# A change to a kernel

A Trainium2 kernel in raw Bass. Each change is traced through the code before it is run; then its result is given, and at the end why.

## The inputs

From the reference program:

~~~python
D_MODEL = 1024
BATCH = 1
SEQ = 256
DEPTH = 1
DEC_BATCH = 8
DEC_SEQ = 4
PAST_LEN = 2048
PAGE_SIZE = 128
D_MIX = D_MODEL
GLA_WIDTH = D_MIX // 2
GLA_HEADS = 4
GLA_DV = GLA_WIDTH // GLA_HEADS
GLA_KDIM = GLA_WIDTH // 2
GLA_DK = GLA_KDIM // GLA_HEADS
GLA_LOWRANK = 16
GLA_NORMALIZER = 16.0
HGRN_WIDTH = D_MIX - GLA_WIDTH
HGRN_EXPAND = 128
HGRN_HEADS = HGRN_WIDTH // HGRN_EXPAND
HGRN_DK = HGRN_EXPAND
HGRN_FDIM = HGRN_HEADS * HGRN_DK
HGRN_DV = HGRN_WIDTH // HGRN_HEADS
D_IN = 2 * GLA_KDIM + 2 * GLA_WIDTH + GLA_LOWRANK + 2 * HGRN_FDIM + 2 * HGRN_WIDTH
CHUNK = 64
N_EXPERTS = 32
TOP_K = 4
D_FF = D_MODEL
SWIGLU_LIMIT = 7.0
SWIGLU_ALPHA = 1.702
MOE_BLOCK = 128
PLE_DIM = 256
EPS = 1e-6
kernel_name = 'hymba_gla_hgrn2_moe_ple_step'
_drawn_inputs = setup_inputs
def setup_inputs(seed: int = 0) -> dict:
    key = jax.random.key(seed)
    ks = jax.random.split(key, 25)
    f32 = jnp.float32
    def nrm(k, shape, scale):
        return jax.random.normal(k, shape, f32) * scale
    return {
        'x_prompt': nrm(ks[0], (BATCH, SEQ, D_MODEL), 1.0),
        'x_sample': nrm(ks[1], (DEC_BATCH, DEC_SEQ, D_MODEL), 1.0),
        'p_prompt': nrm(ks[2], (DEPTH, BATCH, SEQ, PLE_DIM), 1.0),
        'p_sample': nrm(ks[3], (DEPTH, DEC_BATCH, DEC_SEQ, PLE_DIM), 1.0),
        'state_gla': nrm(ks[4], (DEPTH, DEC_BATCH, GLA_HEADS, GLA_DK, GLA_DV), 0.5),
        'state_hgrn': nrm(ks[5], (DEPTH, DEC_BATCH, HGRN_HEADS, HGRN_DK, HGRN_DV), 0.5),
        'g_mix': 1.0 + nrm(ks[6], (DEPTH, D_MODEL), 0.1),
        'w_in': nrm(ks[7], (DEPTH, D_MODEL, D_IN), D_MODEL ** -0.5),
        'w_gk2': nrm(ks[8], (DEPTH, GLA_LOWRANK, GLA_KDIM), GLA_LOWRANK ** -0.5),
        'b_gk2': nrm(ks[9], (DEPTH, GLA_KDIM), 0.1),
        'gn_gla': 1.0 + nrm(ks[10], (DEPTH, GLA_DV), 0.1),
        'lb_logits': nrm(ks[11], (DEPTH + 1, HGRN_FDIM), 0.1),
        'gn_hgrn': 1.0 + nrm(ks[12], (DEPTH, HGRN_DV), 0.1),
        'w_out': nrm(ks[13], (DEPTH, D_MIX, D_MODEL), D_MIX ** -0.5),
        'g_ffn': 1.0 + nrm(ks[14], (DEPTH, D_MODEL), 0.1),
        'w_router': nrm(ks[15], (DEPTH, D_MODEL, N_EXPERTS), D_MODEL ** -0.5),
        'b_router': nrm(ks[16], (DEPTH, N_EXPERTS), 0.01),
        'w_gu': nrm(ks[17], (DEPTH, N_EXPERTS, D_MODEL, 2 * D_FF), D_MODEL ** -0.5),
        'b_gu': nrm(ks[18], (DEPTH, N_EXPERTS, 2 * D_FF), 0.02),
        'w_dn': nrm(ks[19], (DEPTH, N_EXPERTS, D_FF, D_MODEL), D_FF ** -0.5),
        'b_dn': nrm(ks[20], (DEPTH, N_EXPERTS, D_MODEL), 0.02),
        'g_ple': 1.0 + nrm(ks[21], (DEPTH, D_MODEL), 0.1),
        'w_ple_gate': nrm(ks[22], (DEPTH, D_MODEL, D_MODEL), D_MODEL ** -0.5),
        'w_ple_proj': nrm(ks[23], (DEPTH, PLE_DIM, D_MODEL), PLE_DIM ** -0.5),
        'g_final': 1.0 + nrm(ks[24], (D_MODEL,), 0.1),
    }
def setup_inputs(seed=0):
    import zlib
    import numpy as np
    out = dict(_drawn_inputs(seed))
    spreads = {}
    factors = {'b_gu': 6.013, 'b_dn': 6.925, 'g_ple': 3.56}
    for name, (base, spread) in spreads.items():
        noise = np.random.default_rng([zlib.crc32(name.encode()), seed]).standard_normal(out[name].shape)
        drawn = base * np.exp(spread * noise) if base else spread * noise
        out[name] = __import__('jax').numpy.asarray(drawn.astype(out[name].dtype))
    for name, factor in factors.items():
        out[name] = (out[name] * factor).astype(out[name].dtype)
    return out
~~~

## The kernel

This version passes the check below. Parts that the changes do not touch are left out, as marked.

~~~python
from contextlib import ExitStack
import concourse.bass as bass
from concourse import mybir
F32 = mybir.dt.float32
I32 = mybir.dt.int32
U32 = mybir.dt.uint32
ALU = mybir.AluOpType
ACT = mybir.ActivationFunctionType
AX_X = mybir.AxisListType.X
P = 128
BANK = 512
EPS = 1e-6
# ... lines 13 to 18 left out
    def __init__(self, eng, sem, base=0):
        self.eng, self.sem, self.base, self.n = eng, sem, base, 0
    def add(self, ins):
        self.n += 1
        ins.then_inc(self.sem, 1)
    def wait(self):
        self.eng.wait_ge(self.sem, self.base + self.n)
def build(nc, io, out):
    D = io["x_prompt"].shape[2]
    L = io["x_prompt"].shape[1]
    SB, SL = io["x_sample"].shape[:2]
    S = SB * SL
    T = L + S
    E = io["w_router"].shape[2]
    FF = io["w_dn"].shape[2]
# ... lines 34 to 37 left out
    KD = D // P
    KF = FF // P
    TT = L // P
    NT = TT + 1
# ... lines 42 to 49 left out
    tiles = [(t * P, P) for t in range(TT)] + [(L, S)]
    G = 4
# ... lines 52 to 64 left out
    GU_UNITS, DN_UNITS = KD // 2, 2
    UNITS = GU_UNITS + DN_UNITS
    ROWS_GU, ROWS_DN = D // P // GU_UNITS, FF // P // DN_UNITS
    UCOLS = ROWS_GU * 2 * FF
    UHALF = UCOLS // 2
    assert UCOLS == ROWS_DN * D and ROWS_GU == 2 and ROWS_DN == 4 and UHALF == 2 * FF
    with ExitStack() as ctx:
        def sb(name, shape, dt=F32):
            return ctx.enter_context(nc.sbuf_tensor(name, shape, dt))
        def sem(name):
            return ctx.enter_context(nc.semaphore(name))
# ... lines 76 to 122 left out
        tok = sb("tok", [P, NT, D])
        hT = sb("hT", [P, KD, T])
        aT = sb("aT", [P, KD, T])
        acc = sb("acc", [P, KD, T])
# ... lines 127 to 148 left out
        squares = tok[:].rearrange("p t d -> p (t d)")[:, 0:KD * T].rearrange("p (c t) -> p c t", t=T)
        pgt = blk[:, 0:2 * T].rearrange("p (i t) -> p i t", t=T)
        fin = blk[:, 2 * T:(2 + KD) * T].rearrange("p (c t) -> p c t", t=T)
# ... lines 152 to 154 left out
        rcol = sb("rcol", [P, NT])
        rinv = sb("rinv", [P, T])
        lnbuf = sb("lnbuf", [P, T])
        ident = sb("ident", [P, P])
        ones = sb("ones", [P, P])
# ... lines 160 to 167 left out
        eps = sb("eps", [P, 1])
        NV = 4 * KD + PAIRS + 2 * HH + 2
        vec_rows = front_only(P)[0:NV]
        vecT = sb("vecT", [P, NV])
        V_MIX, V_FFN, V_PLE, V_FIN, V_BGK = 0, KD, 2 * KD, 3 * KD, 4 * KD
# ... lines 173 to 207 left out
        ps = ctx.enter_context(nc.psum_tensor("ps", [P, 8, BANK], F32))
# ... lines 209 to 227 left out
        sq_ready = sem("sq_ready")
        ss_ready = sem("ss_ready")
        act_link = sem("act_link")
        rinv_ready = sem("rinv_ready")
# ... lines 232 to 280 left out
        rc_done = sem("rc_done")
# ... lines 282 to 286 left out
        pg_scaled = sem("pg_scaled")
        h3_ready = sem("h3_ready")
        fin_ready = sem("fin_ready")
# ... lines 290 to 331 left out
        ov_hT_copied = sem("ov_hT_copied")
        ov_y_done = sem("ov_y_done")
        ov_y_copied = sem("ov_y_copied")
        ov_st_done = sem("ov_st_done")
        ov_st_copied = sem("ov_st_copied")
        ov_cb_done = sem("ov_cb_done")
# ... lines 338 to 344 stand in the diff
        LATE = LOOP_G * G
        Z_BANK = (0, 0, 0, 4, 0)
        SQ0 = 2
        SQ_LAST = SQ0 + KD + KD // 2
        SUM_BANK = (7, 0, 7)
        P_BANK = (0, 1, 5, 0, 1, 0, 1, 0)
# ... lines 351 to 357 left out
        XG_BANK = (2, 3, 6, 7)
        PAIRS_E = E // 2
        BIAS_PAIR = PAIRS_E // 2
        HALF_Q = QUAD // 2
        def u_place(k, half):
            return (4, 6, 2)[k % 3] + half
        def gathered(g, j):
# ... lines 365 to 370 stand in the diff
            if c < GU_UNITS:
                n = ROWS_GU * P
                return io["w_gu"][0, e, c * n:(c + 1) * n, :].rearrange("(p k) n -> p (k n)", k=ROWS_GU)
            c, n = c - GU_UNITS, ROWS_DN * P
            return io["w_dn"][0, e, c * n:(c + 1) * n, :].rearrange("(p k) n -> p (k n)", k=ROWS_DN)
# ... lines 376 to 378 left out
        slots.append((s0[:].rearrange("p i b v -> p (i b v)"), acc[:].rearrange("p c t -> p (c t)")[:, 0:UHALF]))
# ... lines 380 to 392 left out
        nth = {ec: u for u, ec in enumerate(ORDER)}
        def used(e, c):
            return nth[e, c] + 1
        slot_of, before, turn = [], [], []
# ... lines 397 to 404 left out
        last_use = {i: u for u, i in enumerate(slot_of)}
        pg_slots = [slots[i][k] for i in sorted(range(UNITS), key=lambda i: last_use[i])[0:2] for k in range(2)]
# ... lines 407 to 418 left out
        def overflow_blocks(eng, most, body, after=None):
# ... lines 420 to 441 left out
        def _(sp):
            cols = [(io["w_in"], c0 + j * P) for c0 in group_cols for j in range(G)]
            cols += [(io["w_out"], j * P) for j in range(WSLOTS)]
            def load_cols(i):
                w, c0 = cols[i]
# ... lines 447 to 456 left out
            sp.dma_start(tok[:, 0, :], io["x_prompt"][0, 0:P, :]).then_inc(x0_loaded, 16)
# ... lines 458 to 518 left out
            def load_ple(c):
                sp.dma_start(pg_slots[c].rearrange("p (c n) -> p c n", c=2),
# ... lines 521 to 530 left out
                sp.wait_ge(ov_sel, n * 2 + 1)
                for c in range(UNITS):
                    sp.dma_start(places[c], unit_src(e, c)).then_inc(u_loaded[c], 16)
            def reload_ple(n):
                sp.wait_ge(ov_added, n * KD)
                for c in range(KD // 2):
# ... lines 537 to 549 stand in the diff
        def _(pool):
            lk = Links(pool, pool_link)
            lk.add(pool.memset(ident[:], 0.0))
            lk.add(pool.memset(ones[:], 1.0))
            lk.wait()
            pool.affine_select(out=ident[:], in_=ident[:], compare_op=ALU.not_equal, fill=1.0, base=0,
                               pattern=[[-1, P]], channel_multiplier=1).then_inc(consts_ready, 1)
            pool.affine_select(out=upper[:], in_=ones[:], compare_op=ALU.is_gt, fill=0.0, base=0,
# ... lines 558 to 563 left out
            lk.add(pool.memset(eps[:], EPS))
            lk.add(pool.iota(iota_i, pattern=[[1, BLOCKS * SLOTS]], base=1, channel_multiplier=0))
            lk.wait()
            for q in range(P // E):
                half = q // 2
                pool.dma_start(bgu[q * E:(q + 1) * E, :].rearrange("e (b f) -> e b f", b=2),
                               io["b_gu"][0].rearrange("e (b f) -> e b f", b=2)[:, :, half * BANK:(half + 1) * BANK]) \
# ... lines 571 to 577 left out
            lk.add(pool.affine_select(out=maskf[0:32, P:P + 32], in_=ones[0:32, 0:32], compare_op=ALU.is_ge, fill=0.0,
# ... lines 579 to 588 left out
            for j in range(4):
                pool.dma_start(smask[j * S:(j + 1) * S, :], seqmask[:]).then_inc(smask_loaded, 16)
            pool.tensor_copy(maski[:], maskf).then_inc(consts_ready, 1)
            pool.wait_ge(consts_ready, 6)
            for j in range(1, 4):
                pool.dma_start(maski[j * S:(j + 1) * S, P:P + S], maski[0:S, P:P + S]).then_inc(smask_loaded, 16)
# ... lines 595 to 608 left out
            pool.wait_ge(ss_ready, 2)
            pool.memset(tok[32:64, TT, :], 0.0).then_inc(tok_zeroed, 1)
            pool.wait_ge(tok_zeroed, 1)
            pool.memset(tok[64:P, TT, :], 0.0).then_inc(tok_zeroed, 1)
        @block.scalar
        def _(act):
            lk = Links(act, act_link)
            act.dma_start(tok[:, 1, :], io["x_prompt"][0, P:2 * P, :]).then_inc(x_loaded, 16)
            act.dma_start(tok[0:S, TT, :], io["x_sample"].rearrange("b l d -> (b l) d")).then_inc(x_loaded, 16)
            load_vec_rows(act, VEC_PARTS[4:])
            for c in range(KD):
                act.wait_ge(xg0_ready, c + 1)
                act.copy(hT[:, c, :], ps[:, c, 0:T]).then_inc(xT_copied, 1)
# ... lines 622 to 627 left out
            def inv_rms(k):
                if k != 1:
                    act.preload_act_table_set("natural_log_exp_and_others")
                act.wait_ge(ss_ready, k + 1)
                to, src = (slice(0, E), slice(E, 2 * E)) if k == 1 else (slice(0, P), slice(0, P))
                lk.add(act.activation(lnbuf[to], ps[src, SUM_BANK[k], 0:T], ACT.Ln, bias=eps[src, 0:1], scale=1.0 / D))
                lk.wait()
                act.activation(rinv[to], lnbuf[to], ACT.Exp, scale=-0.5).then_inc(rinv_ready, 1)
            act.wait_ge(xT_copied, KD)
            for c in (0, 4):
                act.activation(squares[:, c:c + 4, :], hT[:, c:c + 4, :], ACT.Square).then_inc(sq_ready, 1)
# ... lines 639 to 641 left out
            act.dma_start(p_tok[0:S, TT, :], io["p_sample"][0].rearrange("b l d -> (b l) d")).then_inc(ple_loaded, 16)
# ... lines 643 to 646 left out
            act.activation(lbt[:, 1:3], lbt[:, 1:3], ACT.Exp).then_inc(lb_exp, 1)
# ... lines 648 to 650 left out
            lk.add(act.activation(gs[:, 2], gs[:, 1], ACT.Exp, scale=-1.0))
            lk.wait()
            act.activation(gs[:, 2], gs[:, 2], ACT.Ln, bias=ones[:, 0:1], scale=1.0).then_inc(gs_exp, 1)
# ... lines 654 to 661 left out
            act.activation(e_q[:, 2:6, :], z[:, Z_Q2:Z_Q2 + G, :], ACT.Sigmoid).then_inc(sig_ready, 1)
            act.activation(e_k[:, 2:6, :], z[:, Z_F2:Z_F2 + G, :], ACT.Sigmoid).then_inc(sig_ready, 1)
            act.wait_ge(forget_ready, 1)
            act.activation(lam[:, PAIRS:KU, :], lam[:, PAIRS:KU, :], ACT.Ln).then_inc(lnf_ready, 1)
            act.wait_ge(cum_ready, 1)
            act.activation(e_b, cum, ACT.Exp).then_inc(e_ready, 1)
            act.wait_ge(d1_ready, 1)
            act.activation(e_q, lam, ACT.Exp).then_inc(e_ready, 1)
            act.activation(e_k, lam, ACT.Exp, scale=-1.0).then_inc(e_ready, 1)
            copy_groups(3, 4)
            act.wait_ge(d3_ready, 1)
            act.activation(e_end, lam, ACT.Exp).then_inc(e_ready, 1)
            copy_groups(4, 5)
            act.wait_ge(z_copied, LATE)
            act.activation(acc[:, 0:G, :], z[:, Z_I2:Z_I2 + G, :], ACT.Sigmoid).then_inc(sig_ready, 1)
            def copy_late(i, bank):
                act.wait_ge(z_done, LATE + i + 1)
                act.copy(z[:, LATE + i, :], ps[:, bank, 0:T]).then_inc(z_copied, 1)
# ... lines 680 to 683 left out
            act.activation(acc[:, 0:G, :], z[:, Z_G1:Z_G1 + G, :], ACT.Sigmoid).then_inc(sig_ready, 1)
            def heads_rinv(i):
# ... lines 686 to 688 left out
                lk.add(act.activation(a, ps[:, O_SUMS[i]:O_SUMS[i] + 4, 0:T], ACT.Ln, bias=eps[:, 0:1], scale=1.0 / P))
                lk.wait()
                act.activation(a, a, ACT.Exp, scale=-0.5).then_inc(orinv_ready, 1)
            def copy_heads(*heads):
                for h in heads:
                    act.wait_ge(o_done, h + 1)
                    act.copy(o_raw[:, h, :], ps[:, O_BANK[h], 0:T]).then_inc(o_copied, 1)
                    act.activation(osq[:, h, :], ps[:, O_BANK[h], 0:T], ACT.Square).then_inc(osq_ready, 1)
# ... lines 697 to 703 left out
            act.activation(z[:, Z_G2:Z_G2 + G, :], z[:, Z_G2:Z_G2 + G, :], ACT.Sigmoid).then_inc(sig_ready, 1)
            heads_rinv(HEADS // 4 - 1)
            for c in range(KD):
                act.wait_ge(h_ready, c + 1)
                act.activation(squares[:, c, :], hT[:, c, :], ACT.Square).then_inc(sq_ready, 1)
            inv_rms(1)
            act.wait_ge(rc_done, 1)
            act.copy(rcol[:, 0:TT], ps[:, 0, 0:TT * P:P]).then_inc(rc_copied, 1)
            act.copy(rcol[0:S, TT:NT], ps[0:S, 0, TT * P:TT * P + 1]).then_inc(rc_copied, 1)
            act.wait_ge(rc_copied, 2)
            for t, (t0, n) in enumerate(tiles):
                act.wait_ge(xn_done, t + 1)
                act.activation(tok[0:n, t, :].rearrange("n (j k p) -> n j k p", k=ROWS_GU, p=P),
                               ps[0:n, XN_BANK[t]:XN_BANK[t] + 2, :].rearrange("p b n -> p (b n)")
                               .rearrange("n (j p k) -> n j k p", k=ROWS_GU, p=P), ACT.Copy,
                               scale=rcol[0:n, t:t + 1]).then_inc(xn_copied, 1)
                if t == 0:
                    act.wait_ge(pk_ready, 1)
                    act.activation(pk[:], pk[:], ACT.Exp).then_inc(pk_exp, 1)
            def copy_gathered(g, j):
                act.wait_ge(xg_done, gathered(g, j))
                n = HALF_Q if g == 0 else QUAD
                bank = XG_BANK[j] if g == 0 else 2
                act.copy(xsT[g % 2][:, 2 * j:2 * j + 2, 0:n, :], ps[:, bank, 0:2 * n * SLOTS].rearrange("p (c x s) -> p c x s", c=2, x=n)) \
# ... lines 728 to 732 left out
            def copy_rows(e):
                act.wait_ge(u_used, used(e, UNITS - 1))
                to = y2[e // 2 % 2][(e % 2) * SLOTS:(e % 2 + 1) * SLOTS]
                if e < E - 1:
                    for half in range(2):
                        act.copy(to[:, half * BANK:(half + 1) * BANK], ps[half * SLOTS:(half + 1) * SLOTS, 5, :]).then_inc(yr_copied, 1)
                else:
                    for n0 in (0, BANK // 2):
                        act.copy(to[:, n0:n0 + BANK // 2], ps[0:SLOTS, ROW_BANK[e], n0:n0 + BANK // 2]).then_inc(yr_copied, 1)
            for j in range(QUAD):
                copy_gathered(0, j)
            def copy_pp(e):
                if PP0 <= e < PP0 + KD:
                    act.wait_ge(pp_done, e - PP0 + 1)
                    act.copy(acc[:, e - PP0, :], ps[:, 4, 0:T]).then_inc(pp_copied, 1)
            for e in range(E):
                act.wait_ge(gate_ready, e + 1)
                act.activation(sbuf, gbuf, ACT.Sigmoid, scale=SWIGLU_ALPHA).then_inc(sigm_ready, 1)
# ... lines 751 to 781 left out
            def extra_block(n, e, j):
# ... lines 783 to 787 left out
                act.activation(sbuf, gbuf, ACT.Sigmoid, scale=SWIGLU_ALPHA).then_inc(ov_sig, 1)
# ... lines 789 to 792 left out
                act.wait_ge(ov_y_done, n + 1)
                act.copy(yrow, ps[:, 5, :]).then_inc(ov_y_copied, 1)
                act.wait_ge(ov_added, n * KD + KD)
            def closing():
                for c in range(KD // 2):
                    act.wait_ge(rows_added, CB_ALL + c + 1)
# ... lines 799 to 825 stand in the diff
            with act.If(most > SLOTS):
                overflow_blocks(act, most, extra_block)
                lk.n = links
                closing()
        @block.tensor
        def _(pe):
            def mm(o, lhsT, rhs, start, stop):
                return pe.matmul(o, lhsT, rhs, start=start, stop=stop, skip_group_check=True)
            def unit(h):
                return h // 2 if h < GH else h - GH + PAIRS
            def dk(i):
                return slice(i * GK, (i + 1) * GK)
            pe.wait_ge(consts_ready, 1)
            def keep_busy(bank, n):
                for i in range(n):
                    mm(ps[:, bank, BANK - P:BANK], ident[:], ident[:], True, True)
            keep_busy(KD - 1, 9)
            pe.wait_ge(x0_loaded, 16)
            def turn_x(c, t):
                t0, n = tiles[t]
                return pe.transpose(ps[:, c, t0:t0 + n], tok[0:n, t, c * P:(c + 1) * P], ident[0:n, 0:n])
# ... lines 847 to 859 left out
            def project_chunk(j, a, base=0):
                for c in range(KD):
                    if a is acc and j == 0:
                        pe.wait_ge(xg0_ready, c + 1)
                    ins = mm(ps[:, base + j, 0:T], wst[:, j, c, :], a[:, c, :], c == 0, c == KD - 1)
                ins.then_inc(z_done, 1)
            for j in range(G):
                pe.wait_ge(w_loaded[j], 16)
                pe.wait_ge(xT_copied, j + 1)
                project_chunk(j, acc)
                if j == 1:
                    pe.wait_ge(consts_ready, 2)
                    pe.wait_ge(sq_summed, 1)
                    mm(ps[:, SUM_BANK[0], 0:T], ones[:], squares[:, 0, :], True, True).then_inc(ss_ready, 1)
                if j == G - 2:
                    pe.wait_ge(r1w_loaded, 16 * 5)
                    pe.wait_ge(norm_ready, KD)
                    pe.wait_ge(rinv_ready, 1)
                    for c in range(KD):
                        q = slice((c % 4) * 32, (c % 4 + 1) * 32)
                        ins = mm(ps[q, 7, 0:T], r1w[:, c, :], aT[:, c, :], c < 4, c >= 4)
                    ins.then_inc(r1_done, 1)
            pe.wait_ge(r1_copied, 1)
            for u in range(PAIRS):
                ins = mm(ps[:, 5 + u, 0:T], gk2[:, u * P:(u + 1) * P], r1T[:], True, True)
            ins.then_inc(gs_done, 1)
            for g in range(1, LOOP_G):
                for j in range(G):
# ... lines 888 to 892 left out
                    project_chunk(j, aT, Z_BANK[g])
# ... lines 894 to 896 left out
            for c in range(PLE // P):
                for t, (t0, n) in enumerate(tiles):
                    ins = pe.transpose(ps[:, 6 + c, t0:t0 + n], p_tok[0:n, t, c * P:(c + 1) * P], ident[0:n, 0:n])
            ins.then_inc(pT_done, 1)
            def late_product(i, bank, c):
                if c == 0:
                    pe.wait_ge(w_loaded[i % G], 16 * (LOOP_G + i // G + 1))
                ins = mm(ps[:, bank, 0:T], wst[:, i % G, c, :], aT[:, c, :], c == 0, c == KD - 1)
                if c == KD - 1:
                    ins.then_inc(z_done, 1)
            def project_late(i, bank):
                for c in range(KD):
                    late_product(i, bank, c)
# ... lines 910 to 915 left out
            for i in range(2):
                for j in range(4):
                    ins = mm(ps[j * S:(j + 1) * S, 4, i * P:(i + 1) * P], e_end[:, unit(4 * i + j), L:T], ident[:], True, True)
# ... lines 919 to 928 left out
            for i in range(2):
                for j in range(4):
                    ins = mm(ps[j * S:(j + 1) * S, 4, i * P:(i + 1) * P], z[:, Z_V + 4 * i + j, L:T], ident[:], True, True)
# ... lines 932 to 934 left out
            for u in range(PAIRS):
                for t in range(TT):
                    for i in range(2):
                        mm(ps[:, 2 * u + i, t * P:(t + 1) * P], e_k[dk(i), u, t * P:(t + 1) * P],
                           qr_pad[dk(i), u, i, t * P:(t + 1) * P], True, True)
                for i in range(2):
                    r = slice((2 * u + i) * S, (2 * u + i + 1) * S)
                    mm(ps[r, 2 * u + i, L:T], e_k[dk(i), u, L:T], qr_pad[dk(i), u, i, L:T], True, True).then_inc(att_done, 1)
            for h in range(GH, HEADS):
                b, u = h % 4, unit(h)
                pe.wait_ge(att_masked, h - 3)
                for t in range(TT):
                    mm(ps[:, b, t * P:(t + 1) * P], e_k[:, u, t * P:(t + 1) * P], e_q[:, u, t * P:(t + 1) * P], True, True)
                r = slice((h % 4) * S, (h % 4 + 1) * S)
                mm(ps[r, b, L:T], e_k[:, u, L:T], e_q[:, u, L:T], True, True).then_inc(att_done, 1)
# ... lines 950 to 993 left out
            def head_samples(h):
                mm(ps[:, O_BANK[h], L:T], smp[:, h // 4, :], ident[:, (h % 4) * S:(h % 4 + 1) * S], False, True).then_inc(o_done, 1)
# ... lines 996 to 1001 left out
            def head_sums(i):
                for h in range(4 * i, 4 * i + 4):
                    pe.wait_ge(osq_ready, h + 1)
                    pe.wait_ge(o_copied, h + 1)
                    mm(ps[:, O_SUMS[i] + h % 4, 0:T], ones[:], osq[:, h, :], True, True).then_inc(oss_ready, 1)
# ... lines 1007 to 1049 left out
            def stream_chunk(c):
                pe.wait_ge(sq_ready, SQ0 + c + 1)
                pe.wait_ge(xg_ready, c + 1)
                ins = mm(ps[E:2 * E, SUM_BANK[1], 0:T], ones[:, 0:E], squares[:, c, :], c == 0, c == KD - 1)
                if c == KD - 1:
                    ins.then_inc(ss_ready, 1)
# ... lines 1056 to 1070 left out
            def rows_chunk(c, t):
                t0, n = tiles[t]
# ... lines 1073 to 1100 left out
            pe.wait_ge(rinv_ready, 2)
            for t, (t0, n) in enumerate(tiles):
                ins = pe.transpose(ps[0:n, 0, t * P:t * P + E], rinv[0:E, t0:t0 + n], ident[0:E, 0:E])
            ins.then_inc(rc_done, 1)
# ... lines 1105 to 1133 left out
            def gather_chunk(g, c):
# ... lines 1135 to 1142 left out
                bank = XG_BANK[j] if g == 0 else 2
# ... lines 1144 to 1187 left out
            def gate_up(e, c):
# ... lines 1189 to 1196 left out
                for b in range(2):
                    w, w0 = weights(e, c // ROWS_GU, c % ROWS_GU), b * FF
# ... lines 1199 to 1211 left out
            def down(e):
# ... lines 1213 to 1218 left out
                for c in range(DN_UNITS):
                    wait_weights(pe, e, GU_UNITS + c)
                    for k in range(ROWS_DN):
# ... lines 1222 to 1224 left out
                        w, w0 = weights(e, GU_UNITS + c, k // 2), (k % 2) * D
                        ins = halves(ROW_BANK[e], rows[:, x0:x0 + SLOTS], w[:, w0:w0 + BANK], w[:, w0 + BANK:w0 + D],
# ... lines 1227 to 1230 left out
                    if c == 0 and PP0 <= e < PP0 + KD:
# ... lines 1232 to 1234 left out
                        for k in range(PLE // P):
                            ins = mm(ps[:, 4, 0:T], w_pp[:, k, i * P:(i + 1) * P], pT[:, k, :], k == 0, k == PLE // P - 1)
# ... lines 1237 to 1239 left out
            for e in range(E):
# ... lines 1241 to 1248 left out
                if e == 0:
                    pe.wait_ge(gate_done, 1)
                    for t, (t0, n) in enumerate(tiles):
                        ins = pe.transpose(ps[0:E, 4, t0:t0 + n], gate_e[0:n, t, :], ident[0:n, 0:n])
# ... lines 1253 to 1275 left out
                if e % 2 == 1:
                    pe.wait_ge(selg_ready, g + 1)
                    pe.wait_ge(hT_copied, e + 1)
                    for t, (t0, m) in enumerate(tiles):
                        ins = pe.transpose(ps[:, 3, t0:t0 + m], selg[0:m, t, j - 1:j + 1, :].rearrange("p a s -> p (a s)"),
# ... lines 1281 to 1284 left out
            def extra_block(n, e, j):
# ... lines 1286 to 1291 left out
                for t, (t0, m) in enumerate(tiles):
                    ins = halves(2, sel[0:m, t, 0, :], tok[0:m, t, 0:D // 2], tok[0:m, t, D // 2:D], t == 0, t == NT - 1)
# ... lines 1294 to 1300 left out
                for c in range(KD):
# ... lines 1302 to 1305 left out
                    for b in range(2):
                        w0 = c * UHALF + b * FF
                        ins = halves(b, xsel[:, x0:x0 + SLOTS], ring[:, w0:w0 + BANK], ring[:, w0 + BANK:w0 + FF], False, c == KD - 1)
# ... lines 1309 to 1315 left out
                for t, (t0, m) in enumerate(tiles):
                    ins = pe.transpose(ps[:, 4, t0:t0 + m], selg[0:m, t, 0:2, :].rearrange("p a s -> p (a s)"), ident[0:m, 0:m])
                ins.then_inc(ov_st_done, 1)
                for c in range(DN_UNITS):
                    j = GU_UNITS + c
                    pe.wait_ge(u_loaded[j], n * 16 + 16 * (turn[last_use[j]] + 1))
                    for k in range(ROWS_DN):
                        x0 = k * P + c * SLOTS
                        w0 = j * UCOLS + k * D
                        ins = halves(5, hidT[:, x0:x0 + SLOTS], ring[:, w0:w0 + BANK], ring[:, w0 + BANK:w0 + D],
# ... lines 1326 to 1329 left out
                for c in range(KD):
                    if c:
                        pe.wait_ge(ov_added, n * KD + c)
                    r = slice((c // (KD // 2)) * SLOTS, (c // (KD // 2) + 1) * SLOTS)
                    x0 = (c % (KD // 2)) * P
                    mm(ps[:, 6, 0:T], yrow[r, x0:x0 + P], selT1[r, :], True, True).then_inc(ov_cb_done, 1)
                pe.wait_ge(ov_added, n * KD + KD)
            def closing(reloads):
# ... lines 1338 to 1340 left out
                pe.wait_ge(rows_added, CB_ALL)
                for c in range(KD):
                    if c == 2:
                        pe.wait_ge(yr_copied, 2 * E)
                    if c == KD // 2:
                        pe.wait_ge(last_copied, 1)
# ... lines 1347 to 1367 stand in the diff
                                pe.wait_ge(w_loaded[k // 2], 16 * (ple_turn[k // 2] + 1 + reloads))
                            pe.wait_ge(xg_ready, KD + k + 1)
                        ins = mm(ps[:, P_BANK[c], 0:T], pg_slots[k // 2][:, (k % 2) * D + c * P:(k % 2) * D + (c + 1) * P], aT[:, k, :], k == 0, k == KD - 1)
                    ins.then_inc(pg_done, 1)
# ... lines 1372 to 1390 stand in the diff
                overflow_blocks(pe, most, extra_block)
                closing(1)
        @block.vector
        def _(dve):
            lk = Links(dve, chain)
            dve.wait_ge(vec_done, 1)
            dve.tensor_copy(vecT[:], ps[:, KD - 1, 0:NV]).then_inc(vec_copied, 1)
            dve.wait_ge(vec_copied, 1)
            for c in range(KD):
                dve.wait_ge(xT_done, c + 1)
                dve.tensor_scalar(acc[:, c, :], ps[:, c, 0:T], vecT[:, V_MIX + c:V_MIX + c + 1], None, ALU.mult).then_inc(xg0_ready, 1)
            dve.wait_ge(sq_ready, 2)
            for n in (4, 2):
                lk.add(dve.tensor_tensor(squares[:, 0:n, :], squares[:, 0:n, :], squares[:, n:2 * n, :], ALU.add))
                lk.wait()
            dve.tensor_tensor(squares[:, 0, :], squares[:, 0, :], squares[:, 1, :], ALU.add).then_inc(sq_summed, 1)
            l0, l1 = vecT[:, V_LB:V_LB + HH], vecT[:, V_LB + HH:V_LB + 2 * HH]
# ... lines 1408 to 1412 left out
            dve.wait_ge(rinv_ready, 1)
            for c in range(KD):
                dve.tensor_tensor(aT[:, c, :], acc[:, c, :], rinv[:], ALU.mult).then_inc(norm_ready, 1)
            for j in range(G):
                dve.wait_ge(z_done, j + 1)
                dve.tensor_tensor(z[:, j, :], ps[:, j, 0:T], rinv[:], ALU.mult).then_inc(z_copied, 1)
            dve.wait_ge(gs_done, 1)
            for u in range(PAIRS):
                lk.add(dve.tensor_scalar(gs[:, 0, u, :], ps[:, 5 + u, 0:T], vecT[:, V_BGK + u:V_BGK + u + 1], None, ALU.add))
# ... lines 1422 to 1465 left out
            for half in range(2):
                r = slice(half * GK, (half + 1) * GK)
# ... lines 1468 to 1480 left out
            for t, (t0, n) in enumerate(tiles):
# ... lines 1482 to 1488 left out
                if t == 0:
# ... lines 1490 to 1492 left out
                    dve.tensor_tensor(i2, i2, acc[:, 0:G, :], ALU.mult).then_inc(v_ready, 1)
            for t in range(TT):
                dve.wait_ge(vt_done, t + 1)
                dve.tensor_copy(tok[:, t, :], ps[:, 2 * t:2 * t + 2, :].rearrange("p b n -> p (b n)")).then_inc(v_copied, 1)
# ... lines 1497 to 1501 left out
            for h in range(HEADS):
# ... lines 1503 to 1505 left out
                r = slice((h % 4) * S, (h % 4 + 1) * S)
                dve.copy_predicated(att[r, h, L:T], maski[r, P:P + S], ps[r, h % 4, L:T]).then_inc(att_masked, 1)
# ... lines 1508 to 1534 left out
            def head_norm(h):
# ... lines 1536 to 1539 left out
                dve.tensor_tensor(acc[:, h, :], o_raw[:, h, :], z[:, Z_G1 + h, :], ALU.mult).then_inc(o_ready, 1)
# ... lines 1541 to 1565 left out
            def seed(e):
                dve.wait_ge(gate_ready, e)
                dve.wait_ge(up_ready, 2 * e - 1)
                for b in range(2):
                    dve.stream_shuffle(ps[:, b, :], bgu[:, b * BANK:(b + 1) * BANK], [e] * 32).then_inc(bias_ready, 1)
# ... lines 1571 to 1575 left out
            for c in range(KD):
                dve.wait_ge(h_done, c + 1)
                dve.tensor_tensor(hT[:, c, :], hT[:, c, :], ps[:, 4 + (c if c < 4 else c % 2), 0:T], ALU.add).then_inc(h_ready, 1)
                dve.wait_ge(h_ready, c + 1)
                dve.tensor_scalar(aT[:, c, :], hT[:, c, :], vecT[:, V_FFN + c:V_FFN + c + 1], None, ALU.mult).then_inc(xg_ready, 1)
# ... lines 1581 to 1615 left out
            for t, (t0, n) in enumerate(tiles):
# ... lines 1617 to 1640 left out
            def add_half(p, half):
# ... lines 1642 to 1645 left out
                a = hT[:, 4 * half + 2:4 * half + 4, :]
                dve.tensor_tensor(a, a, ps[:, CB_BANK[2]:CB_BANK[2] + 2, 0:T], ALU.add).then_inc(rows_added, 1)
                dve.wait_ge(cb_done, k + 2)
                a = hT[:, 4 * half:4 * half + 2, :]
# ... lines 1650 to 1680 left out
            dve.tensor_copy(y2[(PAIRS_E - 1) % 2][SLOTS:P, BANK:D], ps[SLOTS:P, ROW_BANK[E - 1], :]).then_inc(last_copied, 1)
            most = most_rows(dve)
            def extra_block(n, e, j):
# ... lines 1684 to 1692 left out
                for a, b, m in ((0, TT, P), (TT, NT, S)):
# ... lines 1694 to 1705 left out
                for c in range(KD):
                    dve.wait_ge(ov_cb_done, n * KD + (c + 1))
                    dve.tensor_tensor(hT[:, c, :], hT[:, c, :], ps[:, 6, 0:T], ALU.add).then_inc(ov_added, 1)
# ... lines 1709 to 1712 left out
            def closing():
                for m in range(KD // 2):
                    dve.wait_ge(cb_done, CB_ALL + m + 1)
                    a = hT[:, 2 * m:2 * m + 2, :]
# ... lines 1717 to 1719 left out
                    for k in (2 * m, 2 * m + 1):
                        dve.tensor_scalar(aT[:, k, :], hT[:, k, :], vecT[:, V_PLE + k:V_PLE + k + 1], None, ALU.mult) \
                            .then_inc(xg_ready, 1)
                n_sq = SQ0 + KD
                for a, b in ((0, 2), (4, 6)):
                    dve.wait_ge(sq_ready, n_sq + b // 2 + 1)
                    lk.add(dve.tensor_tensor(squares[:, a:a + 2, :], squares[:, a:a + 2, :], squares[:, b:b + 2, :], ALU.add))
                lk.wait()
                lk.add(dve.tensor_tensor(squares[:, 0:2, :], squares[:, 0:2, :], squares[:, 4:6, :], ALU.add))
                lk.wait()
                dve.tensor_tensor(squares[:, 0, :], squares[:, 0, :], squares[:, 1, :], ALU.add).then_inc(sq_summed, 1)
                def finish(c):
                    dve.wait_ge(pg_sig, c + 1)
                    lk.add(dve.tensor_tensor(pgt[:, c % 2], pgt[:, c % 2], acc[:, c, :], ALU.mult))
# ... lines 1734 to 1741 stand in the diff
                    dve.wait_ge(sq_ready, SQ_LAST + c + 1)
                    if c > 1:
# ... lines 1744 to 1761 stand in the diff
            with dve.If(most > SLOTS):
                overflow_blocks(dve, most, extra_block)
                lk.n = links
                closing()
_INS = ["x_prompt", "x_sample", "p_prompt", "p_sample", "state_gla", "state_hgrn", "g_mix", "w_in", "w_gk2", "b_gk2",
        "gn_gla", "lb_logits", "gn_hgrn", "w_out", "g_ffn", "w_router", "b_router", "w_gu", "b_gu", "w_dn", "b_dn",
        "g_ple", "w_ple_gate", "w_ple_proj", "g_final"]
def kernel(**inputs):
# ... lines 1770 to 1774 left out
    for name in _INS:
        a = np.ascontiguousarray(inputs[name])
        arrays[f"in_{name}"] = a
        io[name] = nc.dram_tensor(f"in_{name}", a.shape, mybir.dt.from_np(a.dtype), kind="ExternalInput").ap()
# ... lines 1779 to 1781 left out
    out = [nc.dram_tensor(f"out_{i}", tuple(s), F32, kind="ExternalOutput").ap() for i, s in enumerate(shapes)]
# ... lines 1783 to 1785 left out
~~~

## The check

Each version is built for the chip and then run in the instruction-level simulator with its race detector on. The run must end, and the outputs must be finite and agree with the reference within bounds. A version can fail by a data race, a semaphore race, a deadlock, NaN or inf, wrong values, a read of memory that it has not written, or a refusal by the build. The simulator fills memory that was never written with NaN and refuses most reads of bytes that still belong to an earlier tile.

## Change 1, to the kernel above

~~~diff
--- before.py
+++ after.py
@@ -338,7 +338,8 @@
         ov_added = sem("ov_added")
         pg_done = sem("pg_done")
         pg_sig = sem("pg_sig")
-        out_copied = [sem(f"out_copied{t}") for t in range(NT)]
+        left_copied = sem("left_copied")
+        right_copied = sem("right_copied")
         out_stored = sem("out_stored")
         block = ctx.enter_context(nc.Block())
         LOOP_G = 5
@@ -365,6 +366,9 @@
             return j + 1 if g == 0 else QUAD * g + 2 + j + 1
         def sel_made(g):
             return NT + 1 + g
+        PARTS = (slice(0, P), slice(P, T))
+        PART_BANK = (0, 1)
+        y_rows = [aT[:].rearrange("p c t -> p (c t)")[:, 0:D], tok[:, 1, :], tok[:, TT, :]]
         CB_ALL = (PAIRS_E - 1) * (KD // 2)
         U_ALL = E * UNITS
         def unit_src(e, c):
@@ -537,13 +541,14 @@
                     load_ple(c)
             overflow_blocks(sp, most, load_block, reload_ple)
             def store_half(t, half):
-                sp.wait_ge(out_copied[t], half + 1)
-                sp.dma_start(out[0][0, t * P:(t + 1) * P, half * BANK:(half + 1) * BANK], tok[:, t, half * BANK:(half + 1) * BANK]) \
+                sp.wait_ge((left_copied, right_copied)[half], t + 1)
+                sp.dma_start(out[0][0, t * P:(t + 1) * P, half * BANK:(half + 1) * BANK], y_rows[t][:, half * BANK:(half + 1) * BANK]) \
                     .then_inc(out_stored, 16)
             store_half(0, 0)
+            store_half(0, 1)
             store_half(1, 0)
-            store_half(1, 1)
-            sp.wait_ge(out_copied[TT], 2)
+            sp.wait_ge(left_copied, NT)
+            sp.wait_ge(right_copied, NT)
             sp.dma_start(out[1].rearrange("b l d -> (b l) d"), tok[0:S, TT, :]).then_inc(out_stored, 16)
             sp.wait_ge(out_stored, 16 * 5)
         @block.gpsimd
@@ -799,27 +804,38 @@
                     act.activation(squares[:, 2 * c:2 * c + 2, :], hT[:, 2 * c:2 * c + 2, :], ACT.Square).then_inc(sq_ready, 1)
                 inv_rms(2)
                 act.preload_act_table_set("sigmoid_and_others")
-                for c in range(KD):
+                for c in range(KD - 1):
                     act.wait_ge(pg_scaled, c + 1)
                     act.activation(pgt[:, c % 2], pgt[:, c % 2], ACT.Sigmoid).then_inc(pg_sig, 1)
-                    if c < KD - 1:
-                        act.wait_ge(h3_ready, c + 1)
-                        act.activation(squares[:, c, :], hT[:, c, :], ACT.Square).then_inc(sq_ready, 1)
+                    act.wait_ge(h3_ready, c + 1)
+                    act.activation(squares[:, c, :], hT[:, c, :], ACT.Square).then_inc(sq_ready, 1)
+                for i, cols in enumerate(PARTS):
+                    act.wait_ge(pg_scaled, KD + i)
+                    act.activation(pgt[:, 1, cols], pgt[:, 1, cols], ACT.Sigmoid).then_inc(pg_sig, 1)
                 act.preload_act_table_set("natural_log_exp_and_others")
+                def row_scale(t, bank):
+                    n = tiles[t][1]
+                    lk.add(act.activation(rcol[0:n, t:t + 1], ps[0:n, bank, t:t + 1], ACT.Ln, bias=eps[0:n, 0:1], scale=1.0 / D))
+                def row_exp(t):
+                    n = tiles[t][1]
+                    act.activation(rcol[0:n, t:t + 1], rcol[0:n, t:t + 1], ACT.Exp, scale=-0.5).then_inc(rinv_ready, 1)
                 act.wait_ge(ss_ready, 4)
-                lk.add(act.activation(rcol[:, 0:TT], ps[:, 1, 0:TT], ACT.Ln, bias=eps[:, 0:1], scale=1.0 / D))
-                lk.add(act.activation(rcol[0:S, TT:NT], ps[0:S, 1, TT:NT], ACT.Ln, bias=eps[0:S, 0:1], scale=1.0 / D))
+                row_scale(0, PART_BANK[0])
                 lk.wait()
-                act.activation(rcol[:, 0:TT], rcol[:, 0:TT], ACT.Exp, scale=-0.5).then_inc(rinv_ready, 1)
-                act.activation(rcol[0:S, TT:NT], rcol[0:S, TT:NT], ACT.Exp, scale=-0.5).then_inc(rinv_ready, 1)
-                act.wait_ge(rinv_ready, 5)
-                act.wait_ge(rc_done, 2)
-                for half in range(2):
-                    act.activation(tok[:, 0, half * BANK:(half + 1) * BANK], ps[:, 6 + half, :], ACT.Copy, scale=rcol[:, 0:1]) \
-                        .then_inc(out_copied[0], 1)
-                act.activation(tok[0:S, TT, 0:BANK], ps[0:S, 4, :], ACT.Copy, scale=rcol[0:S, TT:NT]).then_inc(out_copied[TT], 1)
-                act.wait_ge(out_copied[0], 2)
-                act.dma_start(out[0][0, 0:P, BANK:D], tok[:, 0, BANK:D]).then_inc(out_stored, 16)
+                row_exp(0)
+                act.wait_ge(ss_ready, 5)
+                row_scale(1, PART_BANK[1])
+                row_scale(TT, PART_BANK[1])
+                lk.wait()
+                row_exp(1)
+                row_exp(TT)
+                act.wait_ge(rinv_ready, 6)
+                act.wait_ge(rc_done, 3)
+                for t, (t0, n) in enumerate(tiles):
+                    act.activation(y_rows[t][0:n, BANK:D], ps[0:n, (7, 3, 5)[t], :], ACT.Copy, scale=rcol[0:n, t:t + 1]) \
+                        .then_inc(right_copied, 1)
+                act.wait_ge(right_copied, TT)
+                act.dma_start(out[0][0, P:2 * P, BANK:D], tok[:, 1, BANK:D]).then_inc(out_stored, 16)
             links = lk.n
             with act.If(most <= SLOTS):
                 closing()
@@ -1347,21 +1363,29 @@
                     ins = combine(PAIRS_E - 1, c, LAST_BANK[c // 2] + c % 2)
                     if c % 2:
                         ins.then_inc(cb_done, 1)
-                def final_chunk(c):
-                    pe.wait_ge(fin_ready, c + 1)
+                def final_part(c, ts):
+                    pe.wait_ge(fin_ready, KD + 1 if c == KD - 1 and ts[-1] else c + 1)
                     if c == KD // 2:
                         pe.wait_ge(pg_scaled, 3)
-                    for t, (t0, n) in enumerate(tiles):
+                    for t in ts:
+                        t0, n = tiles[t]
                         b = (6, 2)[t] + c // 4 if t < TT else (4, 5)[c // 4]
                         ins = pe.transpose(ps[0:n, b, (c % 4) * P:(c % 4 + 1) * P], fin[:, c, t0:t0 + n], ident[:])
                     return ins
-                def final_sums(c, start, stop):
-                    for t, (t0, n) in enumerate(tiles):
-                        ins = mm(ps[0:n, 1, t:t + 1], squares[:, c, t0:t0 + n], ones[:, 0:1], start and t == 0, stop)
+                def final_sums(part, c, start, stop):
+                    for t in ((0,), (1, TT))[part]:
+                        t0, n = tiles[t]
+                        ins = mm(ps[0:n, PART_BANK[part], t:t + 1], squares[:, c, t0:t0 + n], ones[:, 0:1], start and t < TT, stop)
                     return ins
-                for c in range(KD):
+                def gate_part(i, cols):
+                    pe.wait_ge(pg_scaled, KD - 2 + i)
+                    for k in range(KD):
+                        w0 = (k % 2) * D + (KD - 1) * P
+                        ins = mm(ps[:, PART_BANK[i], cols], pg_slots[k // 2][:, w0:w0 + P], aT[:, k, cols], k == 0, k == KD - 1)
+                    ins.then_inc(pg_done, 1)
+                for c in range(KD - 1):
                     if c >= 2:
-                        pe.wait_ge(pg_scaled, (0, 0, 0, 1, 2, 4, 5, 6)[c])
+                        pe.wait_ge(pg_scaled, (0, 0, 0, 1, 2, 4, 5)[c])
                     for k in range(KD):
                         if c == 0:
                             if k % 2 == 0:
@@ -1372,19 +1396,31 @@
                     if c == 1:
                         pe.wait_ge(sq_summed, 2)
                         mm(ps[:, SUM_BANK[2], 0:T], ones[:], squares[:, 0, :], True, True).then_inc(ss_ready, 1)
-                    if c == 3:
+                    if c == 4:
                         for k in range(3):
-                            final_chunk(k)
-                    if c > 3:
-                        final_chunk(c - 1)
-                pe.wait_ge(pg_scaled, KD - 1)
+                            final_part(k, range(NT))
+                    if c > 4:
+                        final_part(c - 2, range(NT))
+                for i, cols in enumerate(PARTS):
+                    gate_part(i, cols)
+                for c in (KD - 3, KD - 2):
+                    final_part(c, (0,))
+                pe.wait_ge(pg_scaled, KD)
                 pe.wait_ge(sq_summed, KD - 1)
-                final_sums(0, True, False)
+                final_sums(0, 0, True, False)
                 pe.wait_ge(sq_ready, SQ_LAST + KD - 1)
-                final_sums(KD - 2, False, False)
+                final_sums(0, KD - 2, False, False)
                 pe.wait_ge(sq_ready, SQ_LAST + KD)
-                final_sums(KD - 1, False, True).then_inc(ss_ready, 1)
-                final_chunk(KD - 1).then_inc(rc_done, 1)
+                final_sums(0, KD - 1, False, True).then_inc(ss_ready, 1)
+                final_part(KD - 1, (0,)).then_inc(rc_done, 1)
+                for c in (KD - 3, KD - 2):
+                    final_part(c, (1, TT))
+                pe.wait_ge(pg_scaled, KD + 1)
+                final_sums(1, 0, True, False)
+                final_sums(1, KD - 2, False, False)
+                pe.wait_ge(sq_ready, SQ_LAST + KD + 1)
+                final_sums(1, KD - 1, False, True).then_inc(ss_ready, 1)
+                final_part(KD - 1, (1, TT)).then_inc(rc_done, 1)
             with pe.If(most <= SLOTS):
                 closing(0)
             with pe.If(most > SLOTS):
@@ -1734,8 +1770,6 @@
                     lk.wait()
                     dve.tensor_tensor(hT[:, c, :], hT[:, c, :], pgt[:, c % 2], ALU.add).then_inc(h3_ready, 1)
                     dve.wait_ge(h3_ready, c + 1)
-                    if c == KD - 1:
-                        dve.tensor_tensor(squares[:, c, :], hT[:, c, :], hT[:, c, :], ALU.mult).then_inc(sq_ready, 1)
                     dve.tensor_scalar(fin[:, c, :], hT[:, c, :], vecT[:, V_FIN + c:V_FIN + c + 1], None, ALU.mult) \
                         .then_inc(fin_ready, 1)
                 def add_square(c):
@@ -1744,18 +1778,40 @@
                         dve.wait_ge(sq_summed, c + 1)
                     dve.tensor_tensor(squares[:, 0, :], squares[:, 0, :], squares[:, c, :], ALU.add).then_inc(sq_summed, 1)
                 dve.wait_ge(rinv_ready, 3)
-                for c in range(KD):
+                for c in range(KD - 1):
                     dve.wait_ge(pg_done, c + 1)
                     dve.tensor_tensor(pgt[:, c % 2], ps[:, P_BANK[c], 0:T], rinv[:], ALU.mult).then_inc(pg_scaled, 1)
-                    if 2 <= c < KD - 1:
+                    if c >= 2:
                         add_square(c - 1)
                     finish(c)
-                dve.wait_ge(rinv_ready, 5)
-                dve.wait_ge(rc_done, 2)
-                for half in range(2):
-                    dve.tensor_scalar(tok[:, 1, half * BANK:(half + 1) * BANK], ps[:, 2 + half, :], rcol[:, 1:2], None, ALU.mult) \
-                        .then_inc(out_copied[1], 1)
-                dve.tensor_scalar(tok[0:S, TT, BANK:D], ps[0:S, 5, :], rcol[0:S, TT:NT], None, ALU.mult).then_inc(out_copied[TT], 1)
+                c = KD - 1
+                def scale_part(i):
+                    cols = PARTS[i]
+                    dve.wait_ge(pg_done, KD + i)
+                    dve.tensor_tensor(pgt[:, 1, cols], ps[:, PART_BANK[i], cols], rinv[:, cols], ALU.mult).then_inc(pg_scaled, 1)
+                def finish_part(i):
+                    cols = PARTS[i]
+                    dve.wait_ge(pg_sig, KD + i)
+                    lk.add(dve.tensor_tensor(pgt[:, 1, cols], pgt[:, 1, cols], acc[:, c, cols], ALU.mult))
+                    lk.wait()
+                    dve.tensor_tensor(hT[:, c, cols], hT[:, c, cols], pgt[:, 1, cols], ALU.add).then_inc(h3_ready, 1)
+                    dve.wait_ge(h3_ready, KD + i)
+                    dve.tensor_tensor(squares[:, c, cols], hT[:, c, cols], hT[:, c, cols], ALU.mult).then_inc(sq_ready, 1)
+                def weigh_part(i):
+                    cols = PARTS[i]
+                    dve.tensor_scalar(fin[:, c, cols], hT[:, c, cols], vecT[:, V_FIN + c:V_FIN + c + 1], None, ALU.mult) \
+                        .then_inc(fin_ready, 1)
+                scale_part(0)
+                finish_part(0)
+                scale_part(1)
+                weigh_part(0)
+                finish_part(1)
+                weigh_part(1)
+                for t, (t0, n) in enumerate(tiles):
+                    dve.wait_ge(rinv_ready, (4, 6, 6)[t])
+                    dve.wait_ge(rc_done, (2, 3, 3)[t])
+                    dve.tensor_scalar(y_rows[t][0:n, 0:BANK], ps[0:n, (6, 2, 4)[t], :], rcol[0:n, t:t + 1], None, ALU.mult) \
+                        .then_inc(left_copied, 1)
             links = lk.n
             with dve.If(most <= SLOTS):
                 closing()
~~~

### Trace

1. Hunks, in order. With L=256 and S=32: T=288, KD=8, TT=2, NT=3, tiles (0,128), (128,128), (256,32).
 - Semaphores: `out_copied[3]` becomes `left_copied` and `right_copied`.
 - New `PARTS` = columns 0:128 and 128:288; `PART_BANK` (0, 1); `y_rows` = first 1024 columns of `aT`, `tok[:,1]`, `tok[:,TT]`.
 - SP stores: tile 0 in two halves, tile 1 left half, then samples.
 - ACT: gate chunk 7 sigmoid in two parts; Ln/Exp per tile; scaled right halves; one store.
 - PE: `final_part`, `final_sums(part, ...)`, `gate_part`, a new order at the end.
 - DVE: chunk 7 in parts, squares moved into `finish_part`, left halves of all tiles.

2. Gate banks. `P_BANK` gives chunks 0..6 banks 0,1,5,0,1,0,1. `gate_part(0)` writes bank 0 after `pg_scaled` 6, so chunk 5 (bank 0) has been read. `gate_part(1)` writes bank 1 after `pg_scaled` 7, so chunk 6 has been read. While PE writes bank 0, DVE can be reading chunk 6 in bank 1; while PE writes bank 1, DVE reads bank 0. No bank is shared. Each part starts its own group with `k == 0`, and no other group is open in that bank.

3. Counts. `pg_done` is 7 after the loop, then 8 and 9; DVE waits for `KD + i` = 8, 9. `pg_scaled` follows with 8, 9; ACT waits for 8, 9. `pg_sig` 8, 9 matches `finish_part`. `h3_ready` reaches 8, 9 and is waited for at 8, 9. `fin_ready` reaches 8 in `weigh_part(0)` and 9 in `weigh_part(1)`; `final_part(7,(0,))` waits for 8 since `ts[-1]` is 0, and `final_part(7,(1,TT))` waits for 9. All agree.

4. Can PE and DVE block each other? PE: gate 4 (pg_scaled 2), parts 0..2 (fin 3); gate 5 (4), part 3 (fin 4); gate 6 (5), part 4 (fin 5); gate parts (6, 7); parts 5 and 6 of tile 0 (fin 6, 7). Fin 3 needs `pg_done` 3, already issued; fin 5 needs `pg_done` 5, issued; `pg_scaled` 7 needs gate 6, issued. DVE afterwards does scale 0, finish 0 (ACT sigmoid 8), scale 1 (`pg_done` 9, issued before PE waits for anything later), weigh 0, finish 1, weigh 1. PE's `pg_scaled` 8, `sq_ready` +8, fin 8, `pg_scaled` 9, `sq_ready` +9 and fin 9 arise in that stream with no wait back on PE beyond `pg_done`. ACT waits for `h3_ready` 7 before part sigmoids, and that comes from finish(6). No cycle.

5. Is every transpose still made? Chunks 0,1,2 at c=4; 3 at c=5; 4 at c=6; 5, 6, 7 for tile 0, then 5, 6, 7 for tiles 1 and TT. Complete. Banks: tile 0 in 6/7, tile 1 in 2/3, samples in 4/5. Bank 5 also held gate chunk 2; `final_part(4)` waits for `pg_scaled` 3. Bank 7 held SUM_BANK[2], read by ACT before `rinv_ready` 3, which `pg_scaled` 2 presupposes.

6. `sq_ready` mixes ACT and DVE. ACT adds 7 squares past SQ_LAST, DVE adds two. Could the wait for +7 be met by six ACT increments plus DVE's? DVE's first follows `pg_sig` 8, whose sigmoid ACT issues after square 6; the Trainium skill (TensorE page) calls ACT's queue strict FIFO, and that page's PSUM companion says engine-attached updates fire at completion. Square 6 therefore comes ahead of the sigmoid that DVE needs. The next waits are +8 and +9, both DVE's own in order. `add_square(1..5)` takes `sq_summed` from 2 to 7, and PE waits for 7. Closed.

7. `final_sums`. Part 0: tile 0 only, bank 0, column 0, after `pg_scaled` 8, so DVE has read part 0. Start on chunk 0, accumulate on 6 and 7. Part 1: bank 1 after `pg_scaled` 9; t=1 has start True, t=2 has `start and t < TT` False. Does the sample column add to stale gate data? The PSUM page of the Trainium skill says a start clears bits over the whole 2 KiB bank in each quadrant written; t=1 writes 128 partitions, so column 2 has clear bits and is overwritten. Chunks 6 and 7 then add. squares[0] holds the sum of 0..5. The total is right.

8. ACT reads of the sums. After `ss_ready` 4 it reads bank 0 column 0; PE then writes banks 7, 3, 5 and 1, never 0. After `ss_ready` 5 it reads bank 1 columns 1 and 2, and PE writes only 3 and 5. `rinv_ready` goes 3 → 4 (tile 0), 5, 6; DVE waits for (4, 6, 6), ACT for 6. `lk.wait` stands between each Ln and its Exp. DVE reads rcol column 0 while ACT may write columns 1 and 2: distinct bytes.

9. Output banks. DVE reads 6 at `rc_done` 2 while PE may write 3, 5, 1. It reads 2 and 4 after `rc_done` 3. ACT reads 7, 3, 5 after 3. No common bank. `rc_done` 2 comes from the chunk 7 transpose of tile 0, after all of bank 6; the TensorE page says matmuls start and end in program order.

10. Buffer reuse. `squares` occupies tok columns 0:2304. `tok[:,0]` holds squares[0], still read by `final_sums(1,0)`, so an early tile 0 result there would be wrong; it goes to `aT` instead. Who reads aT last? `gate_part(1)`, ending in `pg_done` 9. DVE waited for that in `scale_part(1)`; ACT waited for `pg_scaled` 9. Tile 1 covers columns 1024:2048 (squares 3 to 7) and samples 2048:3072 (end of squares[7]). Both engines write them after `rinv_ready` 6, which follows `ss_ready` 5, set by the last read of squares. DVE's own additions into squares[0] and reads of squares[5] precede PE's `sq_summed` 7.

11. Part operands. `pgt[:,1]` was last used by chunk 5, whose add DVE waited for through `h3_ready` 6. The two parts touch disjoint columns, so scale 1 overlaps nothing of finish 0. `weigh_part(0)` reads hT after `h3_ready` 8. squares[7] is written whole: 0:128 and 128:288. Moving part 1's squares into `final_sums(1,7)` waits for +9. Operand forms and sizes are ordinary (PSUM read by DVE or ACT, fp32).

12. Stores. SP: left 1, right 1, left 2, then left 3 and right 3 for the samples. ACT stores tile 1's right half after `right_copied` 2. That is 4 from SP and 1 from ACT, equal to `16 * 5`. All of out[0] is covered: tile 0 both halves, tile 1 left (SP) and right (ACT). Each copy semaphore has one incrementing engine. SBUF does not grow, and one semaphore fewer is used.

13. Weighing. The lines left out (such as those of `closing`) are unaltered, and no count here contradicts them. The riskiest new access is DVE's early write of tile 0 into `aT` while PE still works on part 1. `dve.wait_ge(pg_done, KD + i)` with i=1 closes it, and squares[0] in `tok[:,0]` is left alone. The next riskiest, the unstarted sample column in bank 1, is closed by the t=1 start. The forecast is that the run ends with matching outputs.

Verdict before the run: it passes the check (chance of passing: 93 in 100).

### Result

The version passed the check. It also gave the right result on a Trainium2 chip.

## Why change 1 passed

A near version failed with a data race:

~~~text
RaceCondition: Single-core race (core 0)
WRITE(tok) without proper synchronization with prior op READ(tok) which is PE instruction #2788, but this WRITE is only synchronized with PE instructions through #2783.
Prior Instruction I-5110 :  PE Matmult wait:S[pg_scaled]>=9 out=[dt.float32@ps_set+513:[[4096, 128], [1, 1]]] in=[dt.float32@ones_set:[[128, 128], [1, 1]], dt.float32@tok_set+128:[[3072, 128], [1, 128]]] start_tensor_calc=True stop_tensor_calc=False tile_size=(128, 128) tile_position=(0, 0) 
[cut]
~~~

From that version to this one:

~~~diff
--- before.py
+++ after.py
@@ -369,4 +369,5 @@
         PARTS = (slice(0, P), slice(P, T))
         PART_BANK = (0, 1)
+        y_rows = [aT[:].rearrange("p c t -> p (c t)")[:, 0:D], tok[:, 1, :], tok[:, TT, :]]
         CB_ALL = (PAIRS_E - 1) * (KD // 2)
         U_ALL = E * UNITS
@@ -542,5 +543,5 @@
             def store_half(t, half):
                 sp.wait_ge((left_copied, right_copied)[half], t + 1)
-                sp.dma_start(out[0][0, t * P:(t + 1) * P, half * BANK:(half + 1) * BANK], tok[:, t, half * BANK:(half + 1) * BANK]) \
+                sp.dma_start(out[0][0, t * P:(t + 1) * P, half * BANK:(half + 1) * BANK], y_rows[t][:, half * BANK:(half + 1) * BANK]) \
                     .then_inc(out_stored, 16)
             store_half(0, 0)
@@ -832,5 +833,5 @@
                 act.wait_ge(rc_done, 3)
                 for t, (t0, n) in enumerate(tiles):
-                    act.activation(tok[0:n, t, BANK:D], ps[0:n, (7, 3, 5)[t], :], ACT.Copy, scale=rcol[0:n, t:t + 1]) \
+                    act.activation(y_rows[t][0:n, BANK:D], ps[0:n, (7, 3, 5)[t], :], ACT.Copy, scale=rcol[0:n, t:t + 1]) \
                         .then_inc(right_copied, 1)
                 act.wait_ge(right_copied, TT)
@@ -1810,5 +1811,5 @@
                     dve.wait_ge(rinv_ready, (4, 6, 6)[t])
                     dve.wait_ge(rc_done, (2, 3, 3)[t])
-                    dve.tensor_scalar(tok[0:n, t, 0:BANK], ps[0:n, (6, 2, 4)[t], :], rcol[0:n, t:t + 1], None, ALU.mult) \
+                    dve.tensor_scalar(y_rows[t][0:n, 0:BANK], ps[0:n, (6, 2, 4)[t], :], rcol[0:n, t:t + 1], None, ALU.mult) \
                         .then_inc(left_copied, 1)
             links = lk.n
~~~

The most fragile place is DVE's left half of tile 0. The only waits that follow `weigh_part(1)` and stand before it are `rinv_ready` 4 and `rc_done` 2, when PE may still have to run `final_sums(1, 0, True, False)`, which reads `squares[:, 0, 128:288]`. `squares` is a view of the first 2304 columns of `tok`. This version writes the half to `y_rows[0]`, which lies in `aT`. The last readers of `aT` are the matmuls of `gate_part(1)`, and `scale_part(1)` has already waited on `dve.wait_ge(pg_done, KD + i)` with i=1, so 9.

The near version wrote `tok[0:n, t, 0:BANK]`, columns 0:512 for t=0. The message names the read: `tok_set+128`, 128 columns, output `ps_set+513`, which is bank 1, column 1, after `pg_scaled` 9. That is the t=1 sum of chunk 0. The writer was ordered with PE only through #2783, not #2788. The message as printed does not name the writer; the DVE line is the likely one, since ACT waits for `rinv_ready` 6 and `rc_done` 3. Before change 1, one `ss_ready` 4 followed all the sums, and every output copy waited for `rinv_ready` 5 behind it.

The rule, an overwrite must be ordered after the last read, comes from the message. Tiles 1 and TT stay in `tok`, because their wait for `rinv_ready` 6 follows `ss_ready` 5.

The trace in hindsight. The forecast was right. Step 10 decided it: it found that `tok[:,0]` "holds squares[0], still read by `final_sums(1,0)`", which is the exact read in the near version's message, and that the tile 0 result goes to `aT` instead. The wait on `pg_done` 9 in `scale_part(1)`, which steps 10 and 13 both cite, already orders DVE's write after `gate_part(1)`.

The recount agrees: 8 × 288 = 2304 columns, tile 1 over 1024:2048, squares[7] over 2016:2304, `sq_ready` +7, +8 and +9, and five stores of 16.

Step 13 notes the left-out lines of `closing`. The pass settles them for the simulator, and the chip run gave the right result as well.

To carry over. When a kernel's tail is split so that one tile's output is written earlier, list every view that shares the destination buffer and compare the writer's waits with the last read of the later part, not only with the reads of the part being finished.
